# Six-sublayer modulated trunk: feed-forward, gated recurrence, windowed attention and gated convolution

A Trainium2 kernel in raw Bass, and a series of changes to it. Each change is traced through the code, then its result is given.

The kernel keeps the activations transposed in `X` and runs six sublayers, each framed by a normalisation, modulation coefficients and a residual add. The sync block streams weights through the six-slot ring `RAW`; the scalar and vector or pool engines split all but the modulation weights into `WH` and `WL`, and the tensor engine multiplies them into PSUM banks. At the start, `IDENT` and ten pieces of parameter rows are loaded, the rows are transposed into `PAR`, and `XS` is transposed through banks 1 to 4 into `X`. Every order between engines is a counted semaphore: loads add 16 each and compute instructions add 1, or 2 on `mod_used` and in one place on `half_used`. `mod_stage("mod0")` computes the first modulation rows, and `pre_stats` sums squares into `bank[1]`.

## The inputs

The reference program's inputs, by name, type and shape:

~~~text
x_prompt: float32 [1, 128, 1024]
x_sample: float32 [1, 256, 1024]
c: float32 [1, 1024]
state_hgrn: float32 [1, 1, 2, 4, 128, 128]
cache_k: float32 [1, 1, 8, 128, 64]
cache_v: float32 [1, 1, 8, 128, 64]
c_ctx: float32 [1024]
mod_w: float32 [2, 1024, 9216]
mod_b: float32 [2, 9216]
norm_pre: float32 [2, 3, 1024]
norm_post: float32 [2, 3, 1024]
ffn_w_in: float32 [2, 2, 1024, 5632]
ffn_w_out: float32 [2, 2, 2816, 1024]
ab_w_in: float32 [1, 1024, 4096]
ab_w_out: float32 [1, 1024, 1024]
a_lb: float32 [1, 2, 512]
a_gnorm: float32 [1, 128]
b_rpb: float32 [1, 8, 15, 31]
cv_w_in: float32 [1, 1024, 3072]
cv_conv: float32 [1, 3, 1024]
cv_w_out: float32 [1, 1024, 1024]
~~~

## The kernel

This version passes the check below. Parts that the changes do not touch are left out, as marked.

~~~python
from contextlib import ExitStack
import numpy as np
import concourse.bass as bass
from concourse import mybir
P = 128
D_MODEL, SEQ, DEC_SEQ, DEPTH = 1024, 128, 256, 2
NT = SEQ + DEC_SEQ
GROUPS = ((0, SEQ), (SEQ, NT))
KD = D_MODEL // P
D_FF = 2816
KF = D_FF // P
D_A = D_MODEL // 2
HEADS_A, HEADS_B, DH = 4, 8, 64
AB_IN = 8 * D_A
GRID_W, NA_COLS, NA_ROWS, ROWS = 64, 16, 8, DEC_SEQ // 64
RPB_W, RPB_H = 2 * NA_COLS - 1, 2 * NA_ROWS - 1
TOKS = NT // P
UNITS = HEADS_A * TOKS
EPS = 1e-6
LB_MAX = 1.0 - 1e-4
LEVELS = 7
PADDED = NT + 3
RING = 6
NEG = -1e30
# ... lines 25 to 27 left out
ALU = mybir.AluOpType
ACT = mybir.ActivationFunctionType
AX = mybir.AxisListType
PAR_MOD, PAR_PRE, PAR_POST, PAR_CONV, PAR_LB, PAR_GN, PAR_COND = 0, 144, 192, 240, 264, 272, 273
PAR_ROWS = 289
SUBLAYERS = (("ffn", 0), ("even", 0), ("ffn", 1), ("ffn", 2), ("odd", 0), ("ffn", 3))
HALF = (0.5, 1.0, 0.5, 0.5, 1.0, 0.5)
MIDDLE = ("modA", "modC", "modE", "modG", "modI")
BETWEEN = ("modB", "modD", "modF", "modH", "modJ")
MOD_GROUPS = {"mod0": 2, "modA": 1, "modB": 2, "modC": 6, "modD": 1, "modE": 1, "modF": 1, "modG": 1, "modH": 1,
              "modI": 1, "modJ": 1}
def first_group(st):
    names = list(MOD_GROUPS)
    return sum(MOD_GROUPS[n] for n in names[:names.index(st)])
MOD_BANK = [7 - g % 2 for g in range(18)]
MOD_BANK[5:11] = [3, 2, 3, 7, 2, 7]
def between(s):
    st = BETWEEN[s - 1]
    return [first_group(st) + n for n in range(MOD_GROUPS[st])] if s else []
# ... lines 47 to 66 left out
    def add(name, n, kind):
        nonlocal slot, split, mod
        stages[name] = dict(a=slot, m=split, q=mod, n=n)
        slot += n
        for _ in range(n):
            if kind == "split":
                split += 1
            else:
                mod += 1
            kinds.append((kind, split, mod))
# ... lines 77 to 85 left out
def trunk(nc, x_prompt, x_sample, c, state_hgrn, cache_k, cache_v, c_ctx, mod_w, mod_b, norm_pre, norm_post,
          ffn_w_in, ffn_w_out, ab_w_in, ab_w_out, a_lb, a_gnorm, b_rpb, cv_w_in, cv_conv, cv_w_out,
          identity, level_masks, window_mask, flip_scaled,
          y_prompt, y_sample, state_new, cache_k_new, cache_v_new, upto=6):
    stages, kinds = plan()
    ctx = ExitStack()
    with ctx:
        def sb(name, shape, dt=F32):
            return ctx.enter_context(nc.sbuf_tensor(name, shape, dt))
        def sem(name):
            return ctx.enter_context(nc.semaphore(name))
        X = sb("X", [P, KD, NT])
        RAW = sb("RAW", [P, RING, 8, 256])
        WH = sb("WH", [P, 4, 8, P], F32R)
        WL = sb("WL", [P, 4, 8, P], F32R)
        TT = sb("TT", [P, 4, NT])
        SQ = sb("SQ", [P, 2, NT])
        ACC = sb("ACC", [P, NT])
        ROOT = sb("ROOT", [P, NT])
        RSTD = sb("RSTD", [P, NT])
        IDENT = sb("IDENT", [P, P])
        ONES = sb("ONES", [P, P])
        LMASK = sb("LMASK", [P, 2 * LEVELS, P // 2], I32)
        WINDOW = sb("WINDOW", [P, GRID_W])
        FLIP = sb("FLIP", [P, P])
        PAR = sb("PAR", [P, NT])
        COND = sb("COND", [P, KD, 32])
        ROWS = sb("ROWS", [P, 256])
        MOD = sb("MOD", [P, 144, 2])
        CA = sb("CA", [P, 6, KD, 2])
        CC = sb("CC", [P, 6, KD, 2])
        LBT = sb("LBT", [P, 4, 8])
        SMALL = sb("SMALL", [P, 3, 4])
        EPSC = sb("EPSC", [P, 1])
        with nc.sbuf_tensor("OUTF", [P, KD, NT], F32) as OUTF:
            pass
        HH = sb("HH", [P, KD, NT], F32R)
        HL = sb("HL", [P, KD, NT], F32R)
        MIX_WORDS = 17152
        with nc.sbuf_tensor("AH", [P, KF, NT], F32R) as AH:
            with nc.sbuf_tensor("AL", [P, KF, NT], F32R) as AL:
                pass
        MIX = sb("MIX", [P, MIX_WORDS])
        def mix(at, *shape):
            n = int(np.prod(shape))
            v = MIX[:, at:at + n]
            if len(shape) == 2:
                return v.rearrange("p (a b) -> p a b", a=shape[0])
            if len(shape) == 3:
                return v.rearrange("p (a b c) -> p a b c", a=shape[0], b=shape[1])
            return v
        W15 = 4 * NT
        BQ, BK, BV = mix(0, 4, NT), mix(W15, 4, NT), mix(2 * W15, TOKS, 512)
        BIAS = mix(3 * W15, 6, GRID_W)
        CKT, CV = mix(3 * W15 + 384, 4, P), mix(3 * W15 + 896, HEADS_B, DH)
        AT0 = 3 * W15 + 1408
        QF, KFW, FF, FB, KBW, V, G = (mix(AT0 + i * W15, 4, NT) for i in range(7))
        VT = mix(AT0 + 5 * W15, TOKS, 512)
        CKR = TT[:, :, :].rearrange("p a b -> p (a b)")[:, 0:512]
        QB = BK
        ATT = mix(2 * W15, UNITS, P)
        ST = mix(3 * W15 + 384, 8, P)
        OUTM = mix(AT0 + 2 * W15, KD, NT)
        KS = TT[:, :, :].rearrange("p a b -> p (a b)").rearrange("p (u t) -> p u t", u=UNITS)
        KTOK = TT[:, :, :].rearrange("p a b -> p (a b)")[:, 0:1024].rearrange("p (h j t) -> p h j t", h=2, j=4)
        KOUT = SQ[:, :, :].rearrange("p a b -> p (a b)")[:, 0:512]
        CB, CG = mix(0, KD, PADDED), mix(KD * PADDED, KD, PADDED)
        U = mix(2 * KD * PADDED, 2, PADDED)
        Y = mix((2 * KD + 2) * PADDED, PADDED)
        OUTC = mix((2 * KD + 3) * PADDED + 1, KD, NT)
        XS = mix(0, TOKS, D_MODEL)
        PS = TT[:, 0:1, :].rearrange("p a (t n) -> p (a t) n", t=3)
        bank = [ctx.enter_context(nc.psum_tensor(f"bank{i}", [P, 512], F32)) for i in range(8)]
        raw_landed = [sem(f"raw_landed{i}") for i in range(RING)]
        setup_landed = sem("setup_landed")
        x_landed = sem("x_landed")
        masks_landed = sem("masks_landed")
        half_hi = sem("half_hi")
        half_ready = sem("half_ready")
        half_used = sem("half_used")
        mod_used = sem("mod_used")
        mod_rows = sem("mod_rows")
        mod_turned = sem("mod_turned")
        mod_cols = sem("mod_cols")
        coef_ready = sem("coef_ready")
        coef_step = sem("coef_step")
        tp_done = sem("tp_done")
        par_ready = sem("par_ready")
        cond_ready = sem("cond_ready")
        lb_step = sem("lb_step")
        const_set = sem("const_set")
        x_ready = sem("x_ready")
        xsq_done = sem("xsq_done")
        stat_done = sem("stat_done")
# ... lines 180 to 191 left out
        sq_added = sem("sq_added")
        delta = sem("delta")
        out_scaled = sem("out_scaled")
        proj_out = sem("proj_out")
# ... lines 196 to 213 left out
        def ring_at(st, j):
            return (stages[st]["a"] + j) % RING, (stages[st]["a"] + j) // RING
        def src_of(st, n):
            def cols(w, col, k0=0, k1=8):
                return w.rearrange("(k p) n -> p k n", p=P)[:, k0:k1, bass.ds(col, 256)]
# ... lines 219 to 223 left out
            if kind == "ffn":
                if st.startswith("in"):
                    return cols(ffn_w_in[f // 2, f % 2], (n // 2) * 256 + (n % 2) * D_FF), 8
                q, r = divmod(n, 3)
                return cols(ffn_w_out[f // 2, f % 2], q * 256, 8 * r, min(8 * r + 8, KF)), min(8, KF - 8 * r)
            if kind == "even":
                if st.startswith("in"):
# ... lines 231 to 233 left out
        AB_ORDER = [10, 11, 14, 15, 12, 13, 0, 1, 6, 7, 2, 3, 4, 5, 8, 9]
        def used(st, n, b):
            return 4 + 2 * (stages[st]["m"] + n) + b + 1
# ... lines 237 to 241 left out
                def half(b=b):
                    if b == 0:
                        e.wait_ge(raw_landed[p], (i + uses + 1) * 16)
                    e.wait_ge(half_used, i * 12 + (2 * m + b + 1))
                    e.activation(WH[:, (2 * m + b) % 4, 0:nk, :], RAW[:, p, 0:nk, b * P:(b + 1) * P],
                                 ACT.Copy).then_inc(half_hi, 1)
                yield_b.append(half)
            return yield_b
        def split_dve(e, st, jj, nk, i=0):
            out = []
            p, _ = ring_at(st, jj)
            m = stages[st]["m"] + jj
            for b in range(2):
                def half(b=b):
                    k = (2 * m + b) % 4
                    e.wait_ge(half_hi, i * 12 + (2 * m + b + 1))
                    e.tensor_tensor(WL[:, k, 0:nk, :], RAW[:, p, 0:nk, b * P:(b + 1) * P],
                                    WH[:, k, 0:nk, :].bitcast(F32), ALU.subtract).then_inc(half_ready, 1)
                out.append(half)
            return out
        def out_nk(st, n):
            kind = SUBLAYERS[int(st[-1])][0]
            return min(8, KF - 8 * (n % 3)) if kind == "ffn" and st.startswith("out") else 8
        def ahead(e, split, s, part, n):
            st, n2 = f"{part}{s}", n + 2
            if n2 >= stages[st]["n"]:
                if part == "out" or SUBLAYERS[s][0] == "even":
                    return [lambda: None] * 2
                st, n2 = f"out{s}", n2 - stages[st]["n"]
            return split(e, st, n2, out_nk(st, n2))
        def ffn_pairs(e, body):
            body(0, 0)
            with e.Fori(0, 3) as i:
                for j in (2, 4, 6):
                    body(i, j)
            body(0, 20)
        def pe_half(e, st, jj, xh, xl, nk, out, first, last, i=0):
            H = 2 * stages[st]["m"] + jj
            e.wait_ge(half_ready, i * 12 + (H + 1))
            k = H % 4
            for kk in range(nk):
                e.matmul(out, WH[:, k, kk, :], xh(kk), start=(first and kk == 0), stop=False)
                e.matmul(out, WH[:, k, kk, :], xl(kk), start=False, stop=False)
                mm = e.matmul(out, WL[:, k, kk, :], xh(kk), start=False, stop=(last and kk == nk - 1))
            mm.then_inc(half_used, 1)
        def pe_four(e, st, outs, order, ready):
            H = 2 * stages[st]["m"]
# ... lines 289 to 300 left out
        def cols3(t):
            return t[:, 0:NT]
        hh = lambda kk: HH[:, kk, :]
        hl = lambda kk: HL[:, kk, :]
        def halves(t, b):
            return t.rearrange("p h n -> p (h n)").rearrange("p (m w i) -> p m w i", w=2, i=b)
        def total(t, b, side):
            v = halves(t, b)[:, :, side, 0:1]
            return v.broadcast_to([P, UNITS * P // (2 * b), b])
        PREP = 17
        block = ctx.enter_context(nc.Block())
        @block.sync
        def _(sp):
            def load(st, jj, src, nk, i=0):
                p, _ = ring_at(st, jj)
                return sp.dma_start(RAW[:, p, 0:nk, :], src).then_inc(raw_landed[p], 16)
            def wait_ring(g):
                if g >= RING:
                    kind, m, q = kinds[g - RING]
                    if kind == "split":
                        sp.wait_ge(half_ready, 2 * m)
                    else:
                        sp.wait_ge(mod_used, q)
            for st, d in stages.items():
                if not st.startswith("mod") and int(st[-1]) >= upto or st == BETWEEN[min(upto, 5) - 1] and upto < 6:
                    break
                if st.startswith("in") and SUBLAYERS[int(st[-1])][0] == "ffn":
                    for n in range(RING):
                        wait_ring(d["a"] + n)
                        load(st, n, *src_of(st, n))
                    w = ffn_w_in[SUBLAYERS[int(st[-1])][1] // 2, SUBLAYERS[int(st[-1])][1] % 2]
                    w = w.rearrange("(k p) n -> p k n", p=P)
                    with sp.Fori(0, 2) as i:
                        for j in range(RING):
                            sp.wait_ge(half_ready, i * 12 + 2 * (d["m"] + j + 1))
                            col = i * 768 + (768 + (j // 2) * 256 + (j % 2) * D_FF)
                            load(st, j, w[:, :, bass.ds(col, 256)], 8)
                    for n in range(18, 22):
                        wait_ring(d["a"] + n)
                        load(st, n, *src_of(st, n))
                else:
                    for n in range(d["n"]):
                        wait_ring(d["a"] + n)
                        load(st, n, *src_of(st, n))
        @block.gpsimd
        def _(pool):
            pool.memset(ONES[:], 1.0)
            pool.memset(COND[:], 0.0)
            pool.memset(EPSC[:], EPS).then_inc(const_set, 1)
            def first_splits(st):
                pool.wait_ge(half_ready, 2 * stages[st]["m"])
                for n in range(2):
                    for half in split_dve(pool, st, n, 8):
                        half()
            def scale_out(s, OUT):
                pool.wait_ge(rstd_done, 2 * s + 2)
                pool.wait_ge(out_done, 4 + 8 * (s + 1))
                for pp in (2, 3):
                    o = OUT[:, 2 * pp:2 * pp + 2, :]
                    pool.tensor_tensor(o, o, RSTD[:].rearrange("p (a n) -> p a n", a=1).broadcast_to([P, 2, NT]),
                                       ALU.mult).then_inc(out_scaled, 1)
            first_splits("in0")
            pool.dma_start(LMASK[:], level_masks).then_inc(masks_landed, 16)
            pool.dma_start(WINDOW[:], window_mask).then_inc(masks_landed, 16)
            pool.dma_start(FLIP[:], flip_scaled).then_inc(masks_landed, 16)
            scale_out(0, OUTF)
            if upto < 2:
                return
            first_splits("in1")
            pool.wait_ge(masks_landed, 16 * 3)
            pool.wait_ge(h_ready, 16)
            pool.dma_start(CKR, cache_k[0, 0].rearrange("h t d -> t h d")).then_inc(ctx_landed, 16)
            pool.dma_start(CV, cache_v[0, 0].rearrange("h t d -> t h d")).then_inc(ctx_landed, 16)
            for h in range(HEADS_B):
                if h >= 1:
                    pool.wait_ge(s_mm, 3 * h)
                for j in range(2):
                    off = h * RPB_H * RPB_W + (5 - j) * RPB_W + NA_COLS - 1 - (GRID_W - 1)
                    pool.dma_start(BIAS[64 * j:64 * j + 64], bass.AP(
                        tensor=b_rpb.tensor, offset=b_rpb.offset + off,
                        ap=[[1, GRID_W], [RPB_W, 6], [1, GRID_W]])).then_inc(bias_landed, 16)
                pool.wait_ge(bias_landed, 32 * (h + 1))
                pool.tensor_tensor(BIAS, BIAS, WINDOW[:].rearrange("p (a b) -> p a b", a=1)
                                   .broadcast_to([P, 6, GRID_W]), ALU.add).then_inc(bias_ready, 1)
            pool.wait_ge(pv_done, 24)
            pool.dma_start(ST, state_hgrn[0, 0].rearrange("w h k v -> k (w h) v")).then_inc(state_landed, 16)
            pool.wait_ge(sig_done, 1)
            for h in range(HEADS_A):
                pool.tensor_scalar(KFW[:, h, :], KFW[:, h, :], LBT[:, 3, h:h + 1], None,
                                   ALU.mult).then_inc(k_scaled, 1)
            for lv in range(LEVELS):
                b = 1 << lv
                for w in range(2):
                    pool.wait_ge(lvl_mm, 2 * lv + w + 1)
                    if lv == 0:
                        pool.wait_ge(prep, PREP)
                    else:
                        pool.wait_ge(lvl_t, 2 * (lv - 1) + w + 1)
                    k = halves((KFW, KBW)[w], b)[:, :, w, :]
                    pool.tensor_tensor(k, k, total((FF, FB)[w], b, 1 - w), ALU.mult).then_inc(lvl_k, 1)
            first_splits("out1")
            for s in range(1, upto):
                scale_out(s, {"ffn": OUTF, "even": OUTM, "odd": OUTC}[SUBLAYERS[s][0]])
                if s + 1 < upto:
                    first_splits(f"in{s + 1}")
        @block.scalar
        def _(act):
            act.dma_start(IDENT[:], identity).then_inc(setup_landed, 16)
            rows = [(PAR_MOD, mod_b.rearrange("l (t p) -> (l t) p", p=P)),
                    (PAR_PRE, norm_pre.rearrange("l j (t p) -> (l j t) p", p=P)),
                    (PAR_POST, norm_post.rearrange("l j (t p) -> (l j t) p", p=P)),
                    (PAR_CONV, cv_conv.rearrange("o w (t p) -> (o w t) p", p=P)),
                    (PAR_LB, a_lb.rearrange("o w (t p) -> (o w t) p", p=P)),
                    (PAR_GN, a_gnorm),
                    (PAR_COND, c_ctx.rearrange("(t p) -> t p", p=P)),
                    (PAR_COND + 8, c[0].rearrange("(t p) -> t p", p=P))]
            n_par = 0
            for r0, src in rows:
                done, n = 0, src.shape[0]
                while done < n:
                    tile, at = divmod(r0 + done, P)
                    k = min(n - done, P - at)
                    act.dma_start(PS[at:at + k, tile, :], src[done:done + k, :]).then_inc(setup_landed, 16)
                    done += k
                    n_par += 1
            assert n_par == 10, n_par
            xr = [x_prompt[0], x_sample[0, 0:P], x_sample[0, P:2 * P]]
            for t in range(TOKS):
                act.dma_start(XS[:, t, :], xr[t]).then_inc(x_landed, 16)
            act.wait_ge(par_ready, 1)
            act.wait_ge(const_set, 1)
            act.activation(COND[:, :, 0:2], PAR[:, PAR_COND:PAR_COND + 16].rearrange("p (g k) -> p k g", g=2),
                           ACT.Silu).then_inc(cond_ready, 1)
            act.wait_ge(lb_step, 1)
            act.activation(LBT[:, 0, :], LBT[:, 1, :], ACT.Exp).then_inc(lb_step, 1)
            def mod_rows_out(g):
                B = bank[MOD_BANK[g]]
                act.wait_ge(mod_used, 4 * g + 4)
                if g >= 1:
                    act.wait_ge(mod_turned, g)
                act.activation(ROWS[:], B[:, 0:256], ACT.Copy).then_inc(mod_rows, 1)
            def mod_cols_out(g):
                B = bank[MOD_BANK[g]]
                act.wait_ge(mod_turned, g + 1)
                act.activation(MOD[:, 8 * g:8 * g + 8, :].rearrange("p t g -> p (t g)"), B[:, 0:16],
                               ACT.Copy).then_inc(mod_cols, 1)
            def root(src, n_in, when):
                act.wait_ge(*when)
                act.activation(ROOT[:], cols3(src), ACT.Sqrt, bias=EPSC[:, 0:1],
                               scale=1.0 / n_in).then_inc(root_done, 1)
            def pre(s):
                groups = between(s)
                for pp in range(4):
                    act.wait_ge(x_ready, 4 * s + pp + 1)
                    if pp >= 2:
                        act.wait_ge(stat_done, 5 * s + pp - 1)
                    act.activation(SQ[:] if pp % 2 == 0 else TT[:, 2:4, :], X[:, 2 * pp:2 * pp + 2, :],
                                   ACT.Square).then_inc(xsq_done, 1)
                    split_act(act, f"in{s}", pp // 2, 8)[pp % 2]()
                    if pp == 1 and len(groups) == 2:
                        mod_rows_out(groups[0])
                if s:
# ... lines 463 to 466 left out
                act.wait_ge(coef_ready, 3 * s + 2)
                for d in range(KD):
                    act.wait_ge(h_scaled, 8 * s + d + 1)
                    for g, (t0, t1) in enumerate(GROUPS):
# ... lines 471 to 473 left out
            def out_tile(s, OUT, st, n, b, d):
                act.wait_ge(half_used, used(st, n, b))
                if d >= 2:
                    act.wait_ge(sq_added, 8 * s + d - 1)
                act.activation(SQ[:, d % 2, :], cols3(bank[4 + d % 4]), ACT.Square).then_inc(out_sq, 1)
                if d == 0:
                    act.wait_ge(coef_ready, 3 * s + 3)
                for g, (t0, t1) in enumerate(GROUPS):
                    a = act.activation(OUT[:, d, t0:t1], bank[4 + d % 4][:, t0:t1], ACT.Copy,
                                       scale=CC[:, s, d, g:g + 1])
                a.then_inc(out_done, 1)
            def post(s):
                root(bank[0], D_MODEL, (stat_done, 5 * s + 5))
# ... lines 487 to 593 left out
                def head_root(h):
                    act.wait_ge(o_stat, h + 1)
                    if h >= 1:
                        act.wait_ge(o_step, 3 * (h - 1) + 1)
                    act.activation(ROOT[:], cols3(bank[h]), ACT.Sqrt, bias=EPSC[:, 0:1],
                                   scale=1.0 / P).then_inc(o_root, 1)
# ... lines 600 to 660 left out
            for n in range(2 * TOKS):
# ... lines 662 to 664 left out
                act.dma_start([y_prompt[0][:, half], y_sample[0, 0:P, half], y_sample[0, P:2 * P, half]][t],
                              XS[:, t, half]).then_inc(y_stored, 16)
            act.wait_ge(y_stored, 32 * TOKS)
        @block.vector
        def _(dve):
            dve.sem_inc(gated, 2)
            dve.sem_inc(act_ready, 2)
            dve.wait_ge(tp_done, 1)
            dve.tensor_copy(PAR[:, 0:PAR_ROWS], bank[0][:, 0:PAR_ROWS]).then_inc(par_ready, 1)
            lb_in = PAR[:, PAR_LB:PAR_LB + 8]
# ... lines 675 to 682 left out
            dve.wait_ge(lb_step, 5)
            dve.tensor_scalar(LBT[:, 2, :], LBT[:, 3, :], 0.0, LB_MAX, ALU.max, ALU.min).then_inc(lb_step, 1)
            dve.wait_ge(lb_step, 6)
            dve.tensor_scalar(LBT[:, 3, :], LBT[:, 2, :], -1.0, 1.0, ALU.mult, ALU.add).then_inc(lb_step, 1)
            for d in range(KD):
                dve.wait_ge(tp_done, 2 + d)
                x = dve.tensor_copy(X[:, d, :], cols3(bank[1 + d % 4]))
                if d % 2:
                    x.then_inc(x_ready, 1)
                else:
                    x.then_inc(delta, 1)
            def coefficients(g):
                m = MOD[:, 8 * g:8 * g + 8, :]
# ... lines 696 to 710 left out
            def rstd(n):
                dve.wait_ge(root_done, n)
                dve.reciprocal(RSTD[:], ROOT[:]).then_inc(rstd_done, 1)
                dve.wait_ge(rstd_done, n)
# ... lines 715 to 721 left out
                def scaled(d):
                    if d >= 2:
                        dve.wait_ge(h_hi, 8 * s + d - 1)
                        dve.wait_ge(h_full, 8 * s + d - 1)
                    dve.tensor_tensor(TT[:, d % 2, :], X[:, d, :], RSTD[:], ALU.mult).then_inc(h_scaled, 1)
# ... lines 727 to 744 left out
            def add_square(s, d):
                dve.wait_ge(out_sq, 8 * s + d + 1)
                if d == 0:
                    dve.tensor_copy(ACC[:], SQ[:, 0, :]).then_inc(sq_added, 1)
                else:
                    dve.wait_ge(sq_added, 8 * s + d)
                    dve.tensor_tensor(ACC[:], ACC[:], SQ[:, d % 2, :], ALU.add).then_inc(sq_added, 1)
            def post(s, OUT):
                rstd(2 * s + 2)
                dve.wait_ge(out_done, 4 + 8 * (s + 1))
                for pp in range(4):
                    if pp >= 2:
                        dve.wait_ge(out_scaled, 2 * s + pp - 1)
                        dve.tensor_tensor(X[:, 2 * pp:2 * pp + 2, :], X[:, 2 * pp:2 * pp + 2, :],
                                          OUT[:, 2 * pp:2 * pp + 2, :], ALU.add).then_inc(x_ready, 1)
                        continue
                    if pp:
                        dve.wait_ge(x_ready, 4 * s + 4 + pp)
                    dve.tensor_tensor(TT[:, 0:2, :], OUT[:, 2 * pp:2 * pp + 2, :],
                                      RSTD[:].rearrange("p (a n) -> p a n", a=1).broadcast_to([P, 2, NT]),
                                      ALU.mult).then_inc(delta, 1)
                    dve.wait_ge(delta, 4 + 2 * s + pp + 1)
                    dve.tensor_tensor(X[:, 2 * pp:2 * pp + 2, :], X[:, 2 * pp:2 * pp + 2, :], TT[:, 0:2, :],
                                      ALU.add).then_inc(x_ready, 1)
            def ffn(s):
                f, st = SUBLAYERS[s][1], f"in{s}"
# ... lines 771 to 797 left out
            def even(s):
                def proj(tau):
                    halves_ahead = ahead(dve, split_dve, s, "in", tau // 2)
                    if AB_ORDER[tau // 2] // 2 not in (3, 7):
                        halves_ahead[tau % 2]()
                    elif tau % 2:
                        halves_ahead[0]()
                        halves_ahead[1]()
# ... lines 806 to 827 left out
                def tick(x):
                    x.then_inc(prep, 1)
                    n[0] += 1
                def gate(t, w, k=False):
                    for h in range(HEADS_A):
                        lb, one_less = LBT[:, 2, 4 * w + h:4 * w + h + 1], LBT[:, 3, 4 * w + h:4 * w + h + 1]
                        if k:
                            tick(dve.tensor_scalar(t[:, h, :], t[:, h, :], one_less, None, ALU.mult))
                        else:
                            tick(dve.tensor_scalar(t[:, h, :], t[:, h, :], one_less, lb, ALU.mult, ALU.add))
# ... lines 838 to 859 left out
                def silu_g():
                    dve.wait_ge(sig_done, 5)
                    dve.tensor_tensor(G, G, OUTF[:, 0:4, :], ALU.mult).then_inc(g_ready, 1)
                def cat_lo(ht):
                    dve.wait_ge(cat_hi, ht + 1)
                    dve.tensor_tensor(HL[:, 4 + ht, :], BQ[:, ht, :], HH[:, 4 + ht, :].bitcast(F32),
                                      ALU.subtract).then_inc(cat_ready, 1)
# ... lines 867 to 900 left out
                for h in range(HEADS_A):
                    dve.wait_ge(st_mm, h + 1)
                    B = bank[3 + h % 2]
# ... lines 904 to 910 left out
                def head_lo(h):
                    dve.wait_ge(cat_hi, 4 + h + 1)
                    dve.tensor_tensor(HL[:, h, :], FF[:, h, :], HH[:, h, :].bitcast(F32),
                                      ALU.subtract).then_inc(cat_ready, 1)
                dve.wait_ge(g_ready, 1)
                for h in range(HEADS_A):
# ... lines 917 to 922 left out
                    dve.wait_ge(o_step, 3 * h + 2)
                    dve.scalar_tensor_tensor(FF[:, h, :], FF[:, h, :], PAR[:, PAR_GN:PAR_GN + 1], G[:, h, :],
                                             ALU.mult, ALU.mult).then_inc(o_step, 1)
                head_lo(HEADS_A - 1)
# ... lines 927 to 932 left out
            def odd(s):
                for t in (CB, CG, U):
                    for at in (0, SEQ + 1, PADDED - 1):
                        x = dve.memset(t[:, :, at:at + 1], 0.0)
                x.then_inc(pads_set, 1)
                dve.wait_ge(pads_set, 1)
                def conv_lo(d):
                    dve.wait_ge(cat_hi, 8 + d + 1)
                    dve.wait_ge(conv_done, d + 1)
                    for g, (t0, t1) in enumerate(GROUPS):
                        x = dve.tensor_tensor(HL[:, d, t0:t1], CG[:, d, t0 + 1 + g:t1 + 1 + g],
                                              HH[:, d, t0:t1].bitcast(F32), ALU.subtract)
                    x.then_inc(cat_ready, 1)
                for tau in range(24):
# ... lines 947 to 968 left out
                    n = PADDED - 2
                    taps = [PAR[:, PAR_CONV + 8 * w + d:PAR_CONV + 8 * w + d + 1] for w in range(3)]
                    y = Y[:, 0:n]
                    dve.tensor_scalar(y, U[:, d % 2, 1:1 + n], taps[1], None, ALU.mult).then_inc(conv_step, 1)
# ... lines 973 to 978 left out
                    dve.tensor_tensor(CG[:, d, 1:1 + n], y, CB[:, d, 1:1 + n], ALU.mult).then_inc(conv_done, 1)
                for d in range(5, KD):
                    conv_lo(d)
                coefficients(first_group(MIDDLE[s]))
# ... lines 983 to 990 left out
            for s in range(upto):
                kind = SUBLAYERS[s][0]
                {"ffn": ffn, "even": even, "odd": odd}[kind](s)
                post(s, {"ffn": OUTF, "even": OUTM, "odd": OUTC}[kind])
                if s < upto - 1:
                    pre(s + 1)
            for n in range(2 * TOKS):
                b, t = divmod(n, TOKS)
                dve.wait_ge(tp_done, 9 + n + 1)
                dve.tensor_copy(XS[:, t, b * 512:(b + 1) * 512], bank[n % 4 + 4][:]).then_inc(y_copied, 1)
        @block.tensor
        def _(pe):
            pe.sem_inc(half_used, 4)
            pe.wait_ge(setup_landed, 16 * 11)
            for t in range(3):
                n = min(P, PAR_ROWS - t * P)
                mm = pe.transpose(bank[0][:, t * P:t * P + n], PS[0:n, t, :], IDENT[0:n, 0:n])
            mm.then_inc(tp_done, 1)
            def mod_pair(st, n):
                k = 4 * first_group(st) + n
                g, q = divmod(k, 4)
                (p0, uses0), (p1, uses1) = ring_at(st, n), ring_at(st, n + 1)
                if q == 0 and g >= 2:
                    pe.wait_ge(mod_cols, g - 1)
                pe.wait_ge(raw_landed[p0], 16 * (uses0 + 1))
                pe.wait_ge(raw_landed[p1], 16 * (uses1 + 1))
                at = (q // 2) * P
                for kk in range(KD):
                    for strip in range(4):
                        half = slice((strip % 2) * P, (strip % 2) * P + P)
                        mm = pe.matmul(bank[MOD_BANK[g]][32 * strip:32 * strip + 32, at:at + P], COND[:, kk, :],
                                       RAW[:, (p0, p1)[strip // 2], kk, half], start=(kk == 0), stop=(kk == KD - 1))
                mm.then_inc(mod_used, 2)
            def mod_turn(g):
                pick = IDENT[:].rearrange("p (q r) -> p q r", r=32)[:, :, 0:2]
                B = bank[MOD_BANK[g]]
                pe.wait_ge(mod_rows, g + 1)
                for h in range(2):
                    mm = pe.matmul(B[:, 8 * h:8 * h + 8].rearrange("p (q g) -> p q g", g=2),
                                   ROWS[:, h * P:(h + 1) * P], pick, start=True, stop=True)
                mm.then_inc(mod_turned, 1)
            def x_turned():
                pe.wait_ge(x_landed, 48)
                for d in range(KD):
                    if d >= 4:
                        pe.wait_ge(delta, (d - 4) // 2 + 1) if d % 2 == 0 else pe.wait_ge(x_ready, (d - 4) // 2 + 1)
                    for t in range(TOKS):
                        mm = pe.transpose(bank[1 + d % 4][:, t * P:(t + 1) * P], XS[:, t, d * P:(d + 1) * P], IDENT[:])
                    mm.then_inc(tp_done, 1)
            def mod_stage(st):
                g0 = first_group(st)
                for n in range(0, stages[st]["n"], 2):
                    mod_pair(st, n)
                    if st == "mod0" and n == 2:
                        x_turned()
                    if n >= 4 and n % 4 == 2:
                        mod_turn(g0 + n // 4 - 1)
                mod_turn(g0 + stages[st]["n"] // 4 - 1)
            def pre_stats(s):
                pe.wait_ge(const_set, 1)
                for pp in range(4):
                    pe.wait_ge(xsq_done, 4 * s + pp + 1)
                    for b in range(2):
                        src = SQ[:, b, :] if pp % 2 == 0 else TT[:, 2 + b, :]
                        mm = pe.matmul(cols3(bank[1]), ONES[:], src, start=(pp + b == 0), stop=(pp == 3 and b == 1))
                    mm.then_inc(stat_done, 1)
            def first_four(s):
                for _ in pe_four(pe, f"in{s}", [cols3(bank[b]) for b in range(4)], range(KD),
                                 lambda kk: pe.wait_ge(h_ready, 8 * s + kk + 1)):
                    pass
            def post_stats(s):
                pe.wait_ge(sq_added, 8 * s + 8)
                pe.matmul(cols3(bank[0]), ONES[:], ACC[:], start=True, stop=True).then_inc(stat_done, 1)
            def ffn(s):
# ... lines 1065 to 1083 left out
                def quarter_pair(i):
                    for j in range(6):
                        r = j % 3
                        for b in range(2):
                            t = 2 * (j // 3) + b
                            if r == 0:
                                pe.wait_ge(out_done, i * 4 + (8 * s + t + 1))
                            if b == 0:
                                pe.wait_ge(act_ready, 2 + 22 * f + min(8 * r + 8, KF))
                            pe_half(pe, st, 2 * j + b, lambda kk: AH[:, 8 * r + kk, :],
                                    lambda kk: AL[:, 8 * r + kk, :], out_nk(st, j), cols3(bank[4 + t]),
                                    r == 0, r == 2, i)
                with pe.Fori(0, 2) as i:
                    quarter_pair(i)
            def out_four(s, order, ready):
                pe.wait_ge(mod_cols, first_group(BETWEEN[s]))
                pe.wait_ge(out_done, 8 * s + 4)
                return pe_four(pe, f"out{s}", [cols3(bank[4 + b]) for b in range(4)], order, ready)
            def out_small(s):
                for n in range(2, 4):
                    for b in range(2):
                        d = 2 * n + b
                        pe.wait_ge(out_done, 8 * s + d + 1)
                        pe_half(pe, f"out{s}", d, hh, hl, 8, cols3(bank[4 + d % 4]), True, True)
            def even(s):
                def proj(tau):
# ... lines 1110 to 1116 left out
                    H = 2 * (stages[f"in{s}"]["m"] + j)
                    k = H % 4
                    pe.wait_ge(half_ready, H + 2)
                    for t in ((0, 1), (2,))[tau % 2]:
                        out = bank[tau % 4][:, (t % 2) * 256:(t % 2) * 256 + 256].rearrange("p (b n) -> p b n", b=2)
                        tok = slice(t * P, (t + 1) * P)
                        for kk in range(KD):
                            pe.matmul(out, HH[:, kk, tok], WH[:, k:k + 2, kk, :], start=(kk == 0), stop=False)
                            pe.matmul(out, HL[:, kk, tok], WH[:, k:k + 2, kk, :], start=False, stop=False)
# ... lines 1126 to 1140 left out
                def fill(count):
                    for _ in range(count):
                        n = filled[0]
                        filled[0] += 2
                        mod_pair("modC", n)
                        if n % 4 == 2 and n // 4 not in (0, 3):
                            mod_turn(g0 + n // 4 - 1)
                for step in range(24 + 3):
                    u = step
                    if u < 24:
                        h, i = divmod(u, 3)
                        ht, pb = h // 2, DH * (h % 2)
                        S = bank[4 + u % 2]
# ... lines 1154 to 1197 left out
                def unit(t, u):
                    return t[:, u // TOKS, (u % TOKS) * P:(u % TOKS + 1) * P]
# ... lines 1200 to 1209 left out
                for lv in range(LEVELS):
                    b = 1 << lv
                    for w in range(2):
# ... lines 1213 to 1224 left out
                        mm.then_inc(lvl_mm, 1)
                        fill(1 if lv < 6 and w == 0 else 0)
                assert filled[0] == stages["modC"]["n"]
                mod_turn(g0 + 5)
                pe.wait_ge(lvl_k, 2 * LEVELS)
                pe.wait_ge(lvl_out, 4 * LEVELS)
                for h in range(HEADS_A + 1):
                    if h < HEADS_A:
                        if h >= 1:
                            pe.wait_ge(k_copied, h)
                        for j, (k, blk) in enumerate(((KFW, 0), (KFW, 1), (KBW, 0), (KBW, 2))):
                            mm = pe.transpose(bank[5][:, j * P:(j + 1) * P], k[:, h, blk * P:(blk + 1) * P], IDENT[:])
                        mm.then_inc(k_turned, 1)
                    g = h - 1
# ... lines 1239 to 1247 left out
                def head_stat(h):
                    pe.wait_ge(o_copied, h + 1)
                    pe.matmul(cols3(bank[h]), ONES[:], SQ[:, h % 2, :], start=True, stop=True).then_inc(o_stat, 1)
                for h in range(HEADS_A):
                    pe.wait_ge(st_ready, 4 * h + 4)
                    O = bank[h]
                    for t in range(TOKS):
                        out = O[:, t * P:(t + 1) * P]
                        terms = [(VT[:, t, h * P:(h + 1) * P], ATT[:, TOKS * h + t, :])]
                        if t > 0:
                            first = (ST[:, h, :], KFW[:, h, P:2 * P])
# ... lines 1259 to 1266 left out
                def cat_wait(kk):
                    pe.wait_ge(cat_ready, kk - 4 + 1 if kk >= 4 else 4 + kk + 1)
# ... lines 1269 to 1274 left out
            def odd(s):
                first_four(s)
                for tau in range(4, 24):
                    if tau >= 20:
                        pe.wait_ge(conv_step, 4 * (tau - 20) + 1)
                    elif tau >= 4:
                        pe.wait_ge(proj_out, 32 + tau - 3)
                    pe_half(pe, f"in{s}", tau, hh, hl, 8, cols3(bank[tau % 4]), True, True)
                mod_stage(MIDDLE[s])
                for _ in out_four(s, range(KD), lambda kk: pe.wait_ge(cat_ready, 8 + kk + 1)):
                    pass
                out_small(s)
            pe.sem_inc(silu_done, 2)
            pe.sem_inc(out_done, 4)
            pe.wait_ge(cond_ready, 1)
            mod_stage("mod0")
            pe.wait_ge(x_ready, 4)
            pre_stats(0)
            for s in range(upto):
                {"ffn": ffn, "even": even, "odd": odd}[SUBLAYERS[s][0]](s)
                post_stats(s)
                if s < upto - 1:
                    pe.wait_ge(out_done, 4 + 8 * (s + 1))
                    groups = between(s + 1)
                    for n in range(0, 4 * len(groups), 2):
                        mod_pair(BETWEEN[s], n)
                    for g in groups[:-1]:
                        mod_turn(g)
                    pre_stats(s + 1)
                    mod_turn(groups[-1])
            for b in range(2):
                pe.wait_ge(x_ready, 4 * upto + 2 + 2 * b)
                for t in range(TOKS):
                    n = TOKS * b + t
                    if n >= 4:
                        pe.wait_ge(y_copied, n - 3)
                    for d in range(4):
                        mm = pe.transpose(bank[n % 4 + 4][:, d * P:(d + 1) * P],
                                          X[:, 4 * b + d, t * P:(t + 1) * P], IDENT[:])
                    mm.then_inc(tp_done, 1)
_INS = ['x_prompt', 'x_sample', 'c', 'state_hgrn', 'cache_k', 'cache_v', 'c_ctx', 'mod_w', 'mod_b', 'norm_pre',
        'norm_post', 'ffn_w_in', 'ffn_w_out', 'ab_w_in', 'ab_w_out', 'a_lb', 'a_gnorm', 'b_rpb', 'cv_w_in',
        'cv_conv', 'cv_w_out']
_OUTS = [(1, 128, 1024), (1, 256, 1024), (1, 1, 2, 4, 128, 128), (1, 1, 8, 128, 64), (1, 1, 8, 128, 64)]
def kernel(**inputs):
# ... lines 1320 to 1323 left out
    given = {name: np.ascontiguousarray(inputs[name]) for name in _INS}
    given |= dict(zip(("identity", "level_masks", "window_mask", "flip_scaled"), constants()))
    for name, a in given.items():
        arrays[f"in_{name}"] = a
        args.append(nc.dram_tensor(f"in_{name}", a.shape, mybir.dt.from_np(a.dtype), kind="ExternalInput").ap())
    for i, shape in enumerate(_OUTS):
        args.append(nc.dram_tensor(f"out_{i}", shape, F32, kind="ExternalOutput").ap())
# ... lines 1331 to 1334 left out
~~~

## The check

Each version is built for the chip and then run in the instruction-level simulator with its race detector on. The run must end, and the outputs must be finite and agree with the reference within bounds. A version can fail by a data race (a PSUM bank conflict among them), a semaphore race, a deadlock, NaN or inf, wrong values, a read of memory that it has not written, or a refusal by the build. The simulator fills memory that was never written with NaN and refuses most reads of bytes that still belong to an earlier tile.

## Change 1, to the kernel above

~~~diff
--- before.py
+++ after.py
@@ -159,7 +159,6 @@
         raw_landed = [sem(f"raw_landed{i}") for i in range(RING)]
         setup_landed = sem("setup_landed")
         x_landed = sem("x_landed")
-        masks_landed = sem("masks_landed")
         half_hi = sem("half_hi")
         half_ready = sem("half_ready")
         half_used = sem("half_used")
@@ -311,6 +310,31 @@
         block = ctx.enter_context(nc.Block())
         @block.sync
         def _(sp):
+            xr = [x_prompt[0], x_sample[0, 0:P], x_sample[0, P:2 * P]]
+            for t in range(TOKS):
+                sp.dma_start(XS[:, t, :], xr[t]).then_inc(x_landed, 16)
+            sp.dma_start(IDENT[:], identity).then_inc(setup_landed, 16)
+            rows = [(PAR_MOD, mod_b.rearrange("l (t p) -> (l t) p", p=P)),
+                    (PAR_PRE, norm_pre.rearrange("l j (t p) -> (l j t) p", p=P)),
+                    (PAR_POST, norm_post.rearrange("l j (t p) -> (l j t) p", p=P)),
+                    (PAR_CONV, cv_conv.rearrange("o w (t p) -> (o w t) p", p=P)),
+                    (PAR_LB, a_lb.rearrange("o w (t p) -> (o w t) p", p=P)),
+                    (PAR_GN, a_gnorm),
+                    (PAR_COND, c_ctx.rearrange("(t p) -> t p", p=P)),
+                    (PAR_COND + 8, c[0].rearrange("(t p) -> t p", p=P))]
+            n_par = 0
+            for r0, src in rows:
+                done, n = 0, src.shape[0]
+                while done < n:
+                    tile, at = divmod(r0 + done, P)
+                    k = min(n - done, P - at)
+                    sp.dma_start(PS[at:at + k, tile, :], src[done:done + k, :]).then_inc(setup_landed, 16)
+                    done += k
+                    n_par += 1
+            assert n_par == 10, n_par
+            sp.dma_start(LMASK[:], level_masks).then_inc(setup_landed, 16)
+            sp.dma_start(WINDOW[:], window_mask).then_inc(setup_landed, 16)
+            sp.dma_start(FLIP[:], flip_scaled).then_inc(setup_landed, 16)
             def load(st, jj, src, nk, i=0):
                 p, _ = ring_at(st, jj)
                 return sp.dma_start(RAW[:, p, 0:nk, :], src).then_inc(raw_landed[p], 16)
@@ -360,14 +384,11 @@
                     pool.tensor_tensor(o, o, RSTD[:].rearrange("p (a n) -> p a n", a=1).broadcast_to([P, 2, NT]),
                                        ALU.mult).then_inc(out_scaled, 1)
             first_splits("in0")
-            pool.dma_start(LMASK[:], level_masks).then_inc(masks_landed, 16)
-            pool.dma_start(WINDOW[:], window_mask).then_inc(masks_landed, 16)
-            pool.dma_start(FLIP[:], flip_scaled).then_inc(masks_landed, 16)
             scale_out(0, OUTF)
             if upto < 2:
                 return
             first_splits("in1")
-            pool.wait_ge(masks_landed, 16 * 3)
+            pool.wait_ge(setup_landed, 16 * 14)
             pool.wait_ge(h_ready, 16)
             pool.dma_start(CKR, cache_k[0, 0].rearrange("h t d -> t h d")).then_inc(ctx_landed, 16)
             pool.dma_start(CV, cache_v[0, 0].rearrange("h t d -> t h d")).then_inc(ctx_landed, 16)
@@ -1001,11 +1022,18 @@
         @block.tensor
         def _(pe):
             pe.sem_inc(half_used, 4)
-            pe.wait_ge(setup_landed, 16 * 11)
+            pe.wait_ge(setup_landed, 16 * 14)
             for t in range(3):
                 n = min(P, PAR_ROWS - t * P)
                 mm = pe.transpose(bank[0][:, t * P:t * P + n], PS[0:n, t, :], IDENT[0:n, 0:n])
             mm.then_inc(tp_done, 1)
+            pe.wait_ge(x_landed, 48)
+            for d in range(KD):
+                if d >= 4:
+                    pe.wait_ge(delta, (d - 4) // 2 + 1) if d % 2 == 0 else pe.wait_ge(x_ready, (d - 4) // 2 + 1)
+                for t in range(TOKS):
+                    mm = pe.transpose(bank[1 + d % 4][:, t * P:(t + 1) * P], XS[:, t, d * P:(d + 1) * P], IDENT[:])
+                mm.then_inc(tp_done, 1)
             def mod_pair(st, n):
                 k = 4 * first_group(st) + n
                 g, q = divmod(k, 4)
@@ -1029,20 +1057,10 @@
                     mm = pe.matmul(B[:, 8 * h:8 * h + 8].rearrange("p (q g) -> p q g", g=2),
                                    ROWS[:, h * P:(h + 1) * P], pick, start=True, stop=True)
                 mm.then_inc(mod_turned, 1)
-            def x_turned():
-                pe.wait_ge(x_landed, 48)
-                for d in range(KD):
-                    if d >= 4:
-                        pe.wait_ge(delta, (d - 4) // 2 + 1) if d % 2 == 0 else pe.wait_ge(x_ready, (d - 4) // 2 + 1)
-                    for t in range(TOKS):
-                        mm = pe.transpose(bank[1 + d % 4][:, t * P:(t + 1) * P], XS[:, t, d * P:(d + 1) * P], IDENT[:])
-                    mm.then_inc(tp_done, 1)
             def mod_stage(st):
                 g0 = first_group(st)
                 for n in range(0, stages[st]["n"], 2):
                     mod_pair(st, n)
-                    if st == "mod0" and n == 2:
-                        x_turned()
                     if n >= 4 and n % 4 == 2:
                         mod_turn(g0 + n // 4 - 1)
                 mod_turn(g0 + stages[st]["n"] // 4 - 1)
@@ -1287,8 +1305,8 @@
             pe.sem_inc(silu_done, 2)
             pe.sem_inc(out_done, 4)
             pe.wait_ge(cond_ready, 1)
+            pe.wait_ge(x_ready, 4)
             mod_stage("mod0")
-            pe.wait_ge(x_ready, 4)
             pre_stats(0)
             for s in range(upto):
                 {"ffn": ffn, "even": even, "odd": odd}[SUBLAYERS[s][0]](s)
~~~

The sync block now loads `XS`, `IDENT`, `PS` and the masks, `masks_landed` goes, the `XS` transposes precede `mod0`, and the scalar block's own loads stay. Two things are to be checked: whether `setup_landed` at `16 * 14` and `x_landed` at 48 mean that all bytes read after them have landed, and whether all writes of `IDENT`, `PS` and `XS` are ordered against each other and their readers.

`setup_landed` is raised by fourteen loads of the sync block and by the eleven that stay at the head of the scalar block: 25 loads, 400 counts, against waits for 224. `x_landed` gets three loads from each block, 96 counts against 48. The scalar block's eleven and any three of the sync block's `IDENT` and `PS` loads make 224 with `LMASK`, `WINDOW` and `FLIP` still in flight, so the counts do not prove what they guard.

`IDENT`, `PS` and `XS` are each written from both queues, and no wait precedes the loads in either block. The Trainium skill's page "DMA: Bandwidth & Descriptors" states that two DMAs are ordered only by waiting on the first one's completion semaphore before issuing the second.

`IDENT` is the scalar block's first load and the sync block's fourth. `PS` is repeated from the sync block's fifth load on, and `XS` only at the scalar block's twelfth. The first clash is the two writes of `IDENT`: a data race. That pair carries equal bytes; the short counts could let bytes be read before they land.

Verdict: it fails with a data race.

Result: the version failed with a data race.

~~~text
RaceCondition: Single-core race (core 0)
WRITE(IDENT) without proper synchronization with prior op WRITE(IDENT) that updates setup_landed to 16, but this WRITE only waited on setup_landed >= 0. Both are SDMA packets (numbered per (queue, engine) ring, over the whole run, in the order their producers registered them): prior is packets on HWDGE queue of Activation (qActDynamicHW) engines 0,1,2,3,4,5,6,7,8,9,10,11,12,13,14,15 (#0 on engine 0); current is packets on HWDGE queue of SP (qSPDynamicHW) engines 0,1,2,3,4,5,6,7,8,9,10,11,12,13,14,15 (#3 on engine 0): different DMA queues, and nothing but a waited semaphore orders packets acros [cut]
[cut]
~~~

## Change 2, to the kernel above

~~~diff
--- before.py
+++ after.py
@@ -311,6 +311,31 @@
         block = ctx.enter_context(nc.Block())
         @block.sync
         def _(sp):
+            xr = [x_prompt[0], x_sample[0, 0:P], x_sample[0, P:2 * P]]
+            for t in range(TOKS):
+                sp.dma_start(XS[:, t, :], xr[t]).then_inc(x_landed, 16)
+            sp.dma_start(IDENT[:], identity).then_inc(setup_landed, 16)
+            rows = [(PAR_MOD, mod_b.rearrange("l (t p) -> (l t) p", p=P)),
+                    (PAR_PRE, norm_pre.rearrange("l j (t p) -> (l j t) p", p=P)),
+                    (PAR_POST, norm_post.rearrange("l j (t p) -> (l j t) p", p=P)),
+                    (PAR_CONV, cv_conv.rearrange("o w (t p) -> (o w t) p", p=P)),
+                    (PAR_LB, a_lb.rearrange("o w (t p) -> (o w t) p", p=P)),
+                    (PAR_GN, a_gnorm),
+                    (PAR_COND, c_ctx.rearrange("(t p) -> t p", p=P)),
+                    (PAR_COND + 8, c[0].rearrange("(t p) -> t p", p=P))]
+            n_par = 0
+            for r0, src in rows:
+                done, n = 0, src.shape[0]
+                while done < n:
+                    tile, at = divmod(r0 + done, P)
+                    k = min(n - done, P - at)
+                    sp.dma_start(PS[at:at + k, tile, :], src[done:done + k, :]).then_inc(setup_landed, 16)
+                    done += k
+                    n_par += 1
+            assert n_par == 10, n_par
+            sp.dma_start(LMASK[:], level_masks).then_inc(setup_landed, 16)
+            sp.dma_start(WINDOW[:], window_mask).then_inc(setup_landed, 16)
+            sp.dma_start(FLIP[:], flip_scaled).then_inc(setup_landed, 16)
             def load(st, jj, src, nk, i=0):
                 p, _ = ring_at(st, jj)
                 return sp.dma_start(RAW[:, p, 0:nk, :], src).then_inc(raw_landed[p], 16)
@@ -360,14 +385,11 @@
                     pool.tensor_tensor(o, o, RSTD[:].rearrange("p (a n) -> p a n", a=1).broadcast_to([P, 2, NT]),
                                        ALU.mult).then_inc(out_scaled, 1)
             first_splits("in0")
-            pool.dma_start(LMASK[:], level_masks).then_inc(masks_landed, 16)
-            pool.dma_start(WINDOW[:], window_mask).then_inc(masks_landed, 16)
-            pool.dma_start(FLIP[:], flip_scaled).then_inc(masks_landed, 16)
             scale_out(0, OUTF)
             if upto < 2:
                 return
             first_splits("in1")
-            pool.wait_ge(masks_landed, 16 * 3)
+            pool.wait_ge(setup_landed, 16 * 14)
             pool.wait_ge(h_ready, 16)
             pool.dma_start(CKR, cache_k[0, 0].rearrange("h t d -> t h d")).then_inc(ctx_landed, 16)
             pool.dma_start(CV, cache_v[0, 0].rearrange("h t d -> t h d")).then_inc(ctx_landed, 16)
@@ -405,28 +427,6 @@
                     first_splits(f"in{s + 1}")
         @block.scalar
         def _(act):
-            act.dma_start(IDENT[:], identity).then_inc(setup_landed, 16)
-            rows = [(PAR_MOD, mod_b.rearrange("l (t p) -> (l t) p", p=P)),
-                    (PAR_PRE, norm_pre.rearrange("l j (t p) -> (l j t) p", p=P)),
-                    (PAR_POST, norm_post.rearrange("l j (t p) -> (l j t) p", p=P)),
-                    (PAR_CONV, cv_conv.rearrange("o w (t p) -> (o w t) p", p=P)),
-                    (PAR_LB, a_lb.rearrange("o w (t p) -> (o w t) p", p=P)),
-                    (PAR_GN, a_gnorm),
-                    (PAR_COND, c_ctx.rearrange("(t p) -> t p", p=P)),
-                    (PAR_COND + 8, c[0].rearrange("(t p) -> t p", p=P))]
-            n_par = 0
-            for r0, src in rows:
-                done, n = 0, src.shape[0]
-                while done < n:
-                    tile, at = divmod(r0 + done, P)
-                    k = min(n - done, P - at)
-                    act.dma_start(PS[at:at + k, tile, :], src[done:done + k, :]).then_inc(setup_landed, 16)
-                    done += k
-                    n_par += 1
-            assert n_par == 10, n_par
-            xr = [x_prompt[0], x_sample[0, 0:P], x_sample[0, P:2 * P]]
-            for t in range(TOKS):
-                act.dma_start(XS[:, t, :], xr[t]).then_inc(x_landed, 16)
             act.wait_ge(par_ready, 1)
             act.wait_ge(const_set, 1)
             act.activation(COND[:, :, 0:2], PAR[:, PAR_COND:PAR_COND + 16].rearrange("p (g k) -> p k g", g=2),
@@ -1001,11 +1001,18 @@
         @block.tensor
         def _(pe):
             pe.sem_inc(half_used, 4)
-            pe.wait_ge(setup_landed, 16 * 11)
+            pe.wait_ge(setup_landed, 16 * 14)
             for t in range(3):
                 n = min(P, PAR_ROWS - t * P)
                 mm = pe.transpose(bank[0][:, t * P:t * P + n], PS[0:n, t, :], IDENT[0:n, 0:n])
             mm.then_inc(tp_done, 1)
+            pe.wait_ge(x_landed, 48)
+            for d in range(KD):
+                if d >= 4:
+                    pe.wait_ge(delta, (d - 4) // 2 + 1) if d % 2 == 0 else pe.wait_ge(x_ready, (d - 4) // 2 + 1)
+                for t in range(TOKS):
+                    mm = pe.transpose(bank[1 + d % 4][:, t * P:(t + 1) * P], XS[:, t, d * P:(d + 1) * P], IDENT[:])
+                mm.then_inc(tp_done, 1)
             def mod_pair(st, n):
                 k = 4 * first_group(st) + n
                 g, q = divmod(k, 4)
@@ -1029,20 +1036,10 @@
                     mm = pe.matmul(B[:, 8 * h:8 * h + 8].rearrange("p (q g) -> p q g", g=2),
                                    ROWS[:, h * P:(h + 1) * P], pick, start=True, stop=True)
                 mm.then_inc(mod_turned, 1)
-            def x_turned():
-                pe.wait_ge(x_landed, 48)
-                for d in range(KD):
-                    if d >= 4:
-                        pe.wait_ge(delta, (d - 4) // 2 + 1) if d % 2 == 0 else pe.wait_ge(x_ready, (d - 4) // 2 + 1)
-                    for t in range(TOKS):
-                        mm = pe.transpose(bank[1 + d % 4][:, t * P:(t + 1) * P], XS[:, t, d * P:(d + 1) * P], IDENT[:])
-                    mm.then_inc(tp_done, 1)
             def mod_stage(st):
                 g0 = first_group(st)
                 for n in range(0, stages[st]["n"], 2):
                     mod_pair(st, n)
-                    if st == "mod0" and n == 2:
-                        x_turned()
                     if n >= 4 and n % 4 == 2:
                         mod_turn(g0 + n // 4 - 1)
                 mod_turn(g0 + stages[st]["n"] // 4 - 1)
@@ -1287,8 +1284,8 @@
             pe.sem_inc(silu_done, 2)
             pe.sem_inc(out_done, 4)
             pe.wait_ge(cond_ready, 1)
+            pe.wait_ge(x_ready, 4)
             mod_stage("mod0")
-            pe.wait_ge(x_ready, 4)
             pre_stats(0)
             for s in range(upto):
                 {"ffn": ffn, "even": even, "odd": odd}[SUBLAYERS[s][0]](s)
~~~

All setup, mask and `XS` loads move to the head of the sync block, the masks count on `setup_landed`, and the `XS` transposes and the `x_ready` wait precede `mod_stage("mod0")`. Two things are to be checked: whether `delta` and `x_ready` can reach the awaited values before any `mod0` matmul, and whether exactly fourteen loads increment `setup_landed`, covering all that its two waits guard.

The moved loop transposes `d` from 0 to 7 right after the `PS` transposes and raises `tp_done` to 9. For `d` 4 to 7 it waits for `delta` 1, `x_ready` 1, `delta` 2 and `x_ready` 2, the vector engine's copies of `d` 0 to 3 out of the same banks 1 to 4. Those copies ask for `tp_done` 2 to 5. The printed waits ahead of them are on `tp_done` 1 and `lb_step`, and the scalar engine's step of `lb_step` waits for `par_ready`, `const_set` and `lb_step` 1. None of these is a `mod0` result. Each odd `d` raises `x_ready`, so 4 follows `tp_done` 9, and that wait still precedes the write of `bank[1]` in `pre_stats(0)`.

`IDENT`, ten `PS` pieces and three masks make fourteen loads, 224 counts, and the scalar and pool copies of those loads are gone. Both waits ask for the full 224, so all fourteen have landed; `XS` has three loads for 48. The tensor engine's wait precedes `tp_done` 1, which gates the vector engine and, through `par_ready`, the scalar engine. The pool waits itself, so no compute engine reads a mask early.

Verdict: it passes the check.

Result: the version passed the check.

## Change 3, on top of change 2

This one passes the check and is taken as given; later changes start from it.

~~~diff
--- before.py
+++ after.py
@@ -159,7 +159,6 @@
         raw_landed = [sem(f"raw_landed{i}") for i in range(RING)]
         setup_landed = sem("setup_landed")
         x_landed = sem("x_landed")
-        masks_landed = sem("masks_landed")
         half_hi = sem("half_hi")
         half_ready = sem("half_ready")
         half_used = sem("half_used")
~~~

## Change 4, on top of change 3

~~~diff
--- before.py
+++ after.py
@@ -1000,7 +1000,7 @@
         @block.tensor
         def _(pe):
             pe.sem_inc(half_used, 4)
-            pe.wait_ge(setup_landed, 16 * 14)
+            pe.wait_ge(setup_landed, 16 * 11)
             for t in range(3):
                 n = min(P, PAR_ROWS - t * P)
                 mm = pe.transpose(bank[0][:, t * P:t * P + n], PS[0:n, t, :], IDENT[0:n, 0:n])
~~~

The tensor engine's first wait on `setup_landed` goes from `16 * 14` to `16 * 11`, while the pool block's wait stays at `16 * 14`. Two things are to be checked: whether `setup_landed` at `16 * 11` means that `IDENT` and all ten pieces of `PS` have landed, and whether every read of `LMASK`, `WINDOW` and `FLIP` is still ordered after its load.

Fourteen loads of the sync block raise `setup_landed`: `IDENT`, ten pieces of `PS`, then `LMASK`, `WINDOW` and `FLIP`. They are issued in that order with no wait between them, so all can be in flight together, and the full sum is 224. The tensor engine now passes at 176, which is 48 short and so leaves three loads' worth of counts open. The Trainium skill's page "DMA: Bandwidth & Descriptors" states that completion is not FIFO per issuing engine, so the open counts need not belong to the last three loads.

One set of loads whose counts meet the wait is this: the last eight `PS` pieces and the three masks, 11 times 16, without `IDENT` and both pieces of `mod_b`. At 176 the transposes can read `PS[0:n, t, :]` and `IDENT[0:n, 0:n]` before their bytes arrive. The wait can be met by different sets of loads, a semaphore race that is real on a chip.

The pool's wait still asks for all 224, so its read of `WINDOW` follows every load. No printed line reads `LMASK` or `FLIP`. The fault lies at the tensor engine's wait.

Verdict: it fails with a semaphore race.

Result: the version failed with a semaphore race.

~~~text
SemaphoreRace: PE (I-5557) waits for semaphore $106 setup_landed >= 176, which can be met by SP (I-55) (incremented it to 16), SP (I-56) (incremented it to 32), SP (I-57) (incremented it to 48), SP (I-58) (incremented it to 64), SP (I-59) (incremented it to 80), SP (I-60) (incremented it to 96), SP (I-61) (incremented it to 112), SP (I-62) (incremented it to 128), SP (I-63) (incremented it to 144), SP (I-64) (incremented it to 160), SP (I-65) (incremented it to 176) and also by SP (I-58) (incremented it to 64), SP (I-59) (incremented it to 80), SP (I-60) (incremented it to 96), SP (I-61) (incremented it to 112), SP (I-62) (incremented it to 128), SP (I-63) (incremented it to 144), SP (I-64) (incremented it to 160), SP (I-65) (incremented it to 176), SP (I-66) (incremented it to 192), SP (I-67) (incremented it to 208), SP (I-68) (incremented it to 224): on hardware the wait may pass after either.
~~~
